# A change to a kernel

A Trainium2 kernel in raw Bass. Each change is traced through the code before it is run; then its result is given, and at the end why.

## The inputs

From the reference program:

~~~python
D_MODEL = 1024
BATCH = 1
SEQ = 1024
DEPTH = 2
SSM_WIDTH = D_MODEL // 2
SSM_GROUP = 16
SSM_GROUPS = SSM_WIDTH // SSM_GROUP
SSM_STATE = 64
DT_MIN = 1e-3
DT_MAX = 1e-1
N_HEADS = 8
QK_NOPE = 64
QK_ROPE = 32
QK_DIM = QK_NOPE + QK_ROPE
V_DIM = 64
Q_LORA = 256
KV_LORA = 128
ROPE_BASE = 10000.0
Q_BLOCK = 128
D_FF = -(-8 * D_MODEL // (3 * 256)) * 256
N_MOD = 6
EPS = 1e-6
IN_SIZES = (SSM_WIDTH, Q_LORA, KV_LORA, QK_ROPE, D_MODEL, D_MODEL)
IN_COLS = SSM_WIDTH + Q_LORA + KV_LORA + QK_ROPE + 2 * D_MODEL
kernel_name = "hybrid_s5_mla_adaln_trunk"
~~~

The reference program's inputs, by name, type and shape:

~~~text
x: float32 [1, 1024, 1024]
c: float32 [1, 1024]
positions: int32 [1, 1024]
w_ada: float32 [2, 1024, 6144]
b_ada: float32 [2, 6144]
norm1_g: float32 [2, 1024]
w_in: float32 [2, 1024, 2976]
ssm_a_re: float32 [2, 32, 64]
ssm_a_im: float32 [2, 32, 64]
ssm_log_dt: float32 [2, 32]
ssm_b_re: float32 [2, 32, 64, 16]
ssm_b_im: float32 [2, 32, 64, 16]
ssm_c_re: float32 [2, 32, 16, 64]
ssm_c_im: float32 [2, 32, 16, 64]
ssm_d: float32 [2, 512]
w_glu: float32 [2, 512, 512]
b_glu: float32 [2, 512]
w_a_out: float32 [2, 512, 1024]
q_norm_g: float32 [2, 256]
w_uq: float32 [2, 256, 768]
kv_norm_g: float32 [2, 128]
w_uk: float32 [2, 128, 512]
w_uv: float32 [2, 128, 512]
w_b_out: float32 [2, 512, 1024]
w_out: float32 [2, 1024, 1024]
norm2_g: float32 [2, 1024]
w_gate: float32 [2, 1024, 2816]
w_up: float32 [2, 1024, 2816]
w_down: float32 [2, 2816, 1024]
final_g: float32 [1024]
~~~

## The kernel

This version passes the check below. Parts that the changes do not touch are left out, as marked.

~~~python
from contextlib import ExitStack
import math
import numpy as np
import concourse.bass as bass
from concourse import mybir
from concourse.alu_op_type import AluOpType as ALU
ACT = mybir.ActivationFunctionType
F32 = mybir.dt.float32
F32R = mybir.dt.float32r
BF16 = mybir.dt.bfloat16
I32 = mybir.dt.int32
P = 128
# ... lines 13 to 27 left out
    def __init__(self, sem, per_layer, before=0):
        self.sem, self.per_layer, self.before = sem, per_layer, before
    def at(self, l, n):
        return l * self.per_layer + (n + self.before)
# ... lines 32 to 67 left out
def trunk(nc, x, c, positions, pos_q, row_consts, state_space, rope_const, w_ada, w_in, w_glu, w_a_out, w_uq, w_uk, w_uv,
# ... lines 69 to 71 left out
    KT = D // P
    TT = SEQ // P
    HALF = SEQ // 2
# ... lines 75 to 81 left out
    FT = w_gate.shape[2] // P
# ... lines 83 to 93 left out
    U_GLU = 32
    U_MERGE = 34
    U_OUT = 42
# ... lines 97 to 112 stand in the diff
    u_dram = nc.dram_tensor("u_scratch", (G, M, CH, NC), F32, kind="Internal").ap()
    y_dram = nc.dram_tensor("y_scratch", (G, M, CH, NC), F32, kind="Internal").ap()
    mask_dram = nc.dram_tensor("mask_scratch", (P, TT, SEQ), BF16, kind="Internal").ap()
# ... lines 116 to 119 left out
    with ctx:
# ... lines 121 to 137 left out
        mod = sb("mod", [P, 6, KT])
# ... lines 139 to 152 left out
        whi = sb("whi", [P, 2, 1024], F32R)
        wlo = sb("wlo", [P, 2, 1024], F32R)
# ... lines 155 to 265 left out
        blocks = sb("blocks", [P, 8, HALF])
# ... lines 267 to 278 left out
        hid_hi, hid_lo = (hid_hi_even, hid_hi_odd), (hid_lo_even, hid_lo_odd)
        place(0)
        e1_hi = sb("e1_hi", [P, 4, HALF], F32R)
# ... lines 282 to 287 left out
        e3_hi = sb("e3_hi", [P, 4, HALF], F32R)
# ... lines 289 to 306 left out
        half = sb("half", [P, SEQ])
# ... lines 308 to 312 left out
        ps = ctx.enter_context(nc.psum_tensor("ps", [P, 8, 512], F32))
# ... lines 314 to 316 left out
        def count(name, per_layer, before=0, credit=0):
            counter = Count(ctx.enter_context(nc.semaphore(name)), per_layer, before + credit)
            if credit:
                credits.append((counter, credit))
            return counter
# ... lines 322 to 421 left out
        glu_mul = count("glu_mul", 4, credit=1)
# ... lines 423 to 425 left out
        mg_free = count("mg_free", KT, credit=2)
# ... lines 427 to 430 left out
        wo_ev = count("wo_ev", KT + 2, credit=2)
        blocks_loaded = [count(f"block{s}_loaded", 16 * LAST) if s not in (0, 6) else
                         count(f"block{s}_loaded", 16 * FT) for s in (0, 1, 2, 3, 6, 7)]
        blocks_loaded[4:4] = (None, None)
# ... lines 435 to 442 stand in the diff
        e_hi = count("e_hi", 16)
# ... lines 444 to 450 stand in the diff
        hid_ready = count("hid_ready", 2 * FT)
        dn_mm = count("dn_mm", 6 * (LAST - 1) + 14)
        dn_ev = count("dn_ev", KT * (LAST + 1), credit=KT)
# ... lines 454 to 485 left out
        KR = kr_pieces()
        def block_number(f, name):
            if f == 1:
# ... lines 489 to 500 stand in the diff
        def block_view(tile, s, j=None):
            view = tile[:, s // 2, (s % 2) * HALF:(s % 2 + 1) * HALF]
            return view if j is None else view[:, j * P:(j + 1) * P]
        def block_hi_part(act, l, f, name, i=0):
            s, r = block_slot(f, name), RAW_SLOT[name]
# ... lines 506 to 512 stand in the diff
                act.wait_ge(slot_used[s].sem, slot_used[s].at(l, block_free(f, name)) + SLOT_STEP[s] * i)
            act.activation(block_view(whi, s), blocks[:, r, :], ACT.Copy).then_inc(block_hi.sem, 1)
        def block_lo_part(pool, l, f, name, i=0):
            s, r = block_slot(f, name), RAW_SLOT[name]
# ... lines 517 to 527 stand in the diff
                last = act.activation(dst(whi[:, s, :]), src(raw[:, s, :]), ACT.Copy)
            last.then_inc(w_hi_done.sem, 1)
        def split_lo(pool, l, n, q=0, pieces=PLAIN):
            s = n % 2
            pool.wait_ge(w_hi_done.sem, w_hi_done.at(l, n + 1) + 2 * q)
            for dst, src in pieces:
                last = pool.tensor_tensor(dst(wlo[:, s, :]), src(raw[:, s, :]), dst(whi[:, s, :].bitcast(F32)),
                                          ALU.subtract)
# ... lines 536 to 543 left out
        def products(pe, outs, w_h, w_l, xs, first, last):
            for o, (x_h, _) in zip(outs, xs):
                pe.matmul(o, w_h, x_h, start=first, stop=False)
            for o, (_, x_l) in zip(outs, xs):
                pe.matmul(o, w_h, x_l, start=False, stop=False)
            return [pe.matmul(o, w_l, x_h, start=False, stop=last) for o, (x_h, _) in zip(outs, xs)]
# ... lines 550 to 588 left out
        def half_cols(t):
            return slice(t * HALF, (t + 1) * HALF)
        def tile_products(pe, s, bank, hi, lo, kts, n_cols=P, col=0, first=True, last=True):
# ... lines 592 to 594 left out
            for wk, xk in kts:
                end = products(pe, [ps[:, bank, :], ps[:, bank + 1, :]], view_h[:, wk, col:col + P],
# ... lines 597 to 798 left out
                        rows = bass.ds((tile - 1 + name.endswith("END")) * P, P)
# ... lines 800 to 872 left out
        def _(pool):
# ... lines 874 to 886 left out
            for l in range(DEPTH):
# ... lines 888 to 1007 left out
                def e_lo_part(m, j):
                    wait(pool, e_hi, l, 4 * (m - 1) + j + 1)
                    value, hi, lo = ((t_late[:, j, :], e2_hi[:, j, :], e2_lo[:, j, :]),
                                     (t_late[:, 4 + j, :], e3_hi[:, j, :], e3_lo[:, j, :]),
                                     (t_low[:, j, :], h_hi[:, j, half_cols(1)], h_lo[:, j, half_cols(1)]))[m - 2]
                    pool.tensor_tensor(lo, value, hi.bitcast(F32), ALU.subtract).then_inc(e_ready.sem, 1)
# ... lines 1014 to 1020 stand in the diff
                for j in range(3):
                    e_lo_part(2, j)
                block_lo_part(pool, l, 1, "DN1")
                e_lo_part(2, 3)
# ... lines 1025 to 1041 stand in the diff
                    if k == 4 and l + 1 < DEPTH:
                        split_lo(pool, l + 1, U_U)
                    add_squares(l + 1, 0, 1, k)
        @block.tensor
        def _(pe):
            pe.wait_ge(pool_const.sem, 2)
            def mean_squares(l, o):
                occ, half = divmod(o, 2)
                wait(pe, sq_added[half], l, (KT - 1) * (occ + 1))
                for t in range(4 * half, 4 * half + 4):
                    last = pe.matmul(ps[:, 6, t:t + 1], sq_sum[:, t * P:(t + 1) * P], mean_col[:, :],
                                     start=True, stop=True)
                last.then_inc(sq_mm.sem, 1)
            def norm_scale(l, o):
                half = o % 2
                wait(pe, rstd_ready, l, o + 1)
                for t in range(4):
                    last = pe.matmul(ps[:, 4 + half, t * P:(t + 1) * P],
                                     rstd[:, 0, 4 * half + t:4 * half + t + 1].broadcast_to([P, P]), ident[:, 0:P],
                                     start=True, stop=True)
                last.then_inc(rb_mm.sem, 1)
            for half in range(2):
                if half:
                    wait(pe, std_ready, 0, 1)
                for k in range(KT):
                    pe.wait_ge(sq_ready[half].sem, k + 1)
                    for t in range(4):
# ... lines 1069 to 1071 left out
                        if t == 2 and k == KT - 1:
                            last.then_inc(sq_added[half].sem, 1)
                    if k == KT - 1:
                        last.then_inc(sq_mm.sem, 1)
                    elif k:
                        last.then_inc(sq_added[half].sem, 1)
                    if half and k == 3:
                        norm_scale(0, 0)
            for l in range(DEPTH):
                def u_products(k, steps):
# ... lines 1082 to 1084 left out
                    for ct, t in steps:
                        bank = U_BANK[ct][t]
                        if k == 0 and bank < 4:
                            wait(pe, dn_ev, l, bank - 3)
# ... lines 1089 to 1144 left out
                def s5_part(h):
                    b, part = divmod(h - S5_LAG[l], 4)
                    if 0 <= b < 8 and part != 2:
                        (batch_transposes, batch_states, None, batch_outputs)[part](b)
                def half_unit(u, b, half):
                    end = tile_products(pe, u % 2, b, h_hi, h_lo, [(k, k) for k in range(4 * half, 4 * half + 4)],
# ... lines 1151 to 1197 left out
                def queries(kind, i, t, bank):
# ... lines 1199 to 1201 left out
                    for k in range(2):
                        end = products(pe, [ps[:, bank, :]], w_h[:, k * P:(k + 1) * P], w_l[:, k * P:(k + 1) * P],
# ... lines 1204 to 1298 left out
                for a in range(2):
                    unit_ready(pe, l, U_GLU + a)
                    for kts in (Y_ORDER[:2], Y_ORDER[2:]) if a == 0 else (Y_ORDER,):
                        if a == 0:
                            wait(pe, y_ready, l, 2 if kts[0] == 0 else 4)
                        for nn in range(2):
                            if 2 * a + nn == 3:
                                wait(pe, o_sum, l, 4 * PAIRS)
                            for k in kts:
                                end = glu_products(a, nn, k)
                            if kts[-1] == Y_ORDER[-1]:
                                end[1].then_inc((glu_mm, unit_used)[nn].sem, 1)
                for t in range(KT):
# ... lines 1312 to 1320 left out
                    for k in range(4):
                        if t == 0:
                            wait(pe, yg_ready, l, k + 1)
                        end = tile_products(pe, j, 4 * j, yg_hi, yg_lo, [(k, k)], first=(k == 0), last=(k == 3))
                    end[1].then_inc(unit_used.sem, 1)
                for n in range(KT - 2):
                    unit_ready(pe, l, U_OUT + n)
                    wait(pe, wo_ev, l, n - 1)
                    for k in range(KT):
                        if n == 0:
                            wait(pe, mg_ready, l, KT if k == KT - 1 else KT - 1)
                        end = tile_products(pe, n % 2, 2 * (n % 2), mg_hi, mg_lo, [(k, k)],
                                            first=(k == 0), last=(k == KT - 1))
                    end[1].then_inc(unit_used.sem, 1)
# ... lines 1335 to 1357 left out
                def block_ready(f, name, i):
                    pe.wait_ge(block_lo.sem, block_lo.at(l, block_number(f, name) + 1) + 18 * i)
                def block_product(f, name, i, banks):
                    block_ready(f, name, i)
                    s, bank = block_slot(f, name), ps[:, banks + BANK[name], :]
                    opens, added = name in ("A11", "S1", "S2", "S3"), name in ("A12", "A22", "S4")
                    for j, (x_h, x_l) in enumerate(FACTORS[name]):
                        w_h, w_l = block_view(whi, s, j), block_view(wlo, s, j)
                        pe.matmul(bank, w_h, x_h, start=opens and j == 0, stop=False, skip_group_check=added)
                        pe.matmul(bank, w_h, x_l, start=False, stop=False, skip_group_check=added)
                        end = pe.matmul(bank, w_l, x_h, start=False, stop=(j == 3), skip_group_check=added)
                    end.then_inc(slot_used[s].sem, 1)
                def down_tiles(f, i, banks, tiles):
                    side = (f - 1) % 2
                    for d in tiles:
                        if d == 0:
                            pe.wait_ge(hid_ready.sem, hid_ready.at(l, 2 * f) + 4 * i)
                        if d % 4 == 0:
                            block_ready(f, "DN1" if d else "DN0", i)
                        s = block_slot(f, "DN1" if d >= 4 else "DN0")
                        if d >= 2:
                            pe.wait_ge(dn_ev.sem, dn_ev.at(l, KT * (f - 1) + d - 1) + 2 * KT * i)
                        b = banks + 2 * (d % 2)
                        end = products(pe, [ps[:, b, :], ps[:, b + 1, :]], block_view(whi, s, d % 4),
                                       block_view(wlo, s, d % 4),
                                       [(hid_hi[side][:, half_cols(t)], hid_lo[side][:, half_cols(t)]) for t in range(2)],
                                       True, True)
                        end[1].then_inc((slot_used[s] if d % 4 == 3 else dn_mm).sem, 1)
                def ffn_unit(f, i=0):
                    up_banks, down_banks = 4 * (f % 2), 4 - 4 * (f % 2)
                    pe.wait_ge(dn_ev.sem, dn_ev.at(l, KT * (f - 2) + 7) + 2 * KT * i)
                    block_product(f, "A11", i, up_banks)
                    if f == 2:
                        wait(pe, e1_ready, l, 4)
                    pe.wait_ge(dn_ev.sem, dn_ev.at(l, KT * (f - 1)) + 2 * KT * i)
# ... lines 1393 to 1402 stand in the diff
                    down_tiles(f, i, down_banks, (4, 5))
                    if f == 2:
                        wait(pe, e_ready, l, 12)
                    pe.wait_ge(c_sum.sem, c_sum.at(l, 5 * (f - 2) + 2) + 10 * i)
                    block_product(f, "A22", i, up_banks)
                    down_tiles(f, i, down_banks, (6, 7))
                    pe.wait_ge(c_sum.sem, c_sum.at(l, 5 * (f - 2) + 3) + 10 * i)
                    block_product(f, "S4", i, up_banks)
                def plain_part(name, t):
                    if t == 0:
                        block_ready(1, name, 0)
                    s, k = PLAIN_SLOT[name], 4 * (name in ("A12", "A22"))
                    bank = ps[:, 4 + t + 2 * (name in ("A21", "A22")), :]
                    for j in range(4):
                        w_h, w_l, cols_ = block_view(whi, s, j), block_view(wlo, s, j), half_cols(t)
                        pe.matmul(bank, w_h, h_hi[:, k + j, cols_], start=k + j == 0, stop=False)
                        pe.matmul(bank, w_h, h_lo[:, k + j, cols_], start=False, stop=False)
                        end = pe.matmul(bank, w_l, h_hi[:, k + j, cols_], start=False, stop=k + j == KT - 1)
                    if name == "A22":
                        end.then_inc(slot_used[3].sem, 1)
                    elif t:
                        end.then_inc(slot_used[s].sem, 3 if name == "A21" else 1)
                def plain_unit():
                    for name in ("A11", "A12"):
                        for t in range(2):
                            plain_part(name, t)
                    down_tiles(1, 0, 0, (0, 1))
                    plain_part("A21", 0)
                    down_tiles(1, 0, 0, (2, 3))
                    plain_part("A21", 1)
                    down_tiles(1, 0, 0, (4, 5))
# ... lines 1434 to 1484 stand in the diff
                            unit_ready(pe, l, U_FFN + w_i)
                        wait(pe, h_ready, l, KT * (2 + t) + k + 1)
                        last = tile_half(pe, w_i, 2 * w_i + t, t, h_hi, h_lo, k, k == 0, k == KT - 1)
                        if t and k == 3:
                            last.then_inc(slot_used[2 * w_i].sem, 1)
# ... lines 1490 to 1494 left out
                mean_squares(l, 3)
# ... lines 1496 to 1526 left out
        def _(act):
# ... lines 1528 to 1534 left out
            def square(l, occ, t, k, tile=None):
                wait(act, sq_added[t], l, (KT - 1) * occ + (max(k - 2, 1) if k >= 2 else 0))
                act.activation(sq_ring[:, 2 * t + k % 2, :], x_sb[:, k if tile is None else tile, half_cols(t)], ACT.Square)\
                    .then_inc(sq_ready[t].sem, 1)
            def norm_std(l, o):
                t = 4 * (o % 2)
                wait(act, sq_mm, l, o + 1)
                act.activation(std[:, 0, t:t + 4], ps[:, 6, t:t + 4], ACT.Sqrt, bias=eps_col[:, :])\
                    .then_inc(std_ready.sem, 1)
# ... lines 1544 to 1578 left out
            for l in range(DEPTH):
# ... lines 1580 to 1635 left out
                def s5_part(h):
                    b, part = divmod(h - S5_LAG[l], 4)
# ... lines 1638 to 1804 left out
                for part, tiles in enumerate((slice(0, 2), slice(2, KT))):
                    act.dma_start(x_sb[:, tiles, :], xs_dram[:, tiles, :]).then_inc(x_back[part].sem, 16)
                for n in range(KT - 2):
                    split_hi(act, l, U_OUT + n + 2)
                    wait(act, wo_ev, l, n + 1)
                    if n == 0:
                        for part in x_back:
                            wait(act, part, l, 16)
# ... lines 1813 to 1835 left out
                def e_hi_part(m, j):
# ... lines 1837 to 1842 left out
                    elif j == 0:
                        wait(act, slot_used[2], l, 4)
# ... lines 1845 to 1847 left out
                def first_silu(t):
# ... lines 1849 to 1851 left out
                    act.activation(s_half[:, t, :], ps[:, t, :], ACT.Silu).then_inc(silu_done.sem, 1)
                def plain_silu(t):
                    if t == 0:
                        wait(act, slot_used[1], l, 1)
                    wait(act, hid_ready, l, t + 1)
                    act.activation(s_half[:, t, :], ps[:, 4 + t, :], ACT.Silu).then_inc(silu_done.sem, 1)
                def hid_hi_part(f, t, i=0):
                    act.wait_ge(hid_mul.sem, hid_mul.at(l, 2 * f + t + 1) + 4 * i)
                    if t == 0 and f >= 2:
                        act.wait_ge(slot_used[3].sem, slot_used[3].at(l, 2 * f - 2) + 4 * i)
                    elif t == 0 and f == 1:
                        wait(act, e_ready, l, 12)
                    copy(hid_hi[f % 2][:, half_cols(t)], s_half[:, t, :]).then_inc(hid_hi_done.sem, 1)
                def gate_silu(f, i, up_banks):
                    act.wait_ge(slot_used[2].sem, slot_used[2].at(l, 3 * f - 1) + 6 * i)
# ... lines 1867 to 1873 stand in the diff
                    act.wait_ge(c_sum.sem, c_sum.at(l, 5 * (f - 2)) + 10 * i)
                    copy(c_part[:, 0, :], ps[:, up_banks, :]).then_inc(p1_copied.sem, 1)
                def ffn_unit(f, i=0):
                    up_banks = 4 * (f % 2)
                    p1_copy(f, i, up_banks)
# ... lines 1879 to 1890 stand in the diff
                for k in range(KT):
                    hidden_hi(l, 3, k)
                    if k == 4:
                        block_hi_part(act, l, 1, "A11")
                for name in ("A21", "A12"):
                    block_hi_part(act, l, 1, name)
                for t in range(2):
                    first_silu(t)
                block_hi_part(act, l, 1, "A22")
                for j in range(4):
                    e_hi_part(1, j)
                for t in range(2):
                    hid_hi_part(0, t)
                block_hi_part(act, l, 1, "DN0")
                for j in range(3):
                    e_hi_part(2, j)
                block_hi_part(act, l, 1, "DN1")
# ... lines 1908 to 1910 left out
                for t in range(2):
                    plain_silu(t)
# ... lines 1913 to 1921 stand in the diff
                with act.Fori(0, (LAST - 3) // 2) as i:
                    for f in (2, 3):
# ... lines 1924 to 1948 stand in the diff
                norm_rows(l + 1, 0)
                for k in range(3):
                    if l + 1 < DEPTH:
                        hidden_hi(l + 1, 0, k)
                    last_square(1, 5 + k)
                if l + 1 < DEPTH:
                    split_hi(act, l + 1, U_U + 1)
            norm_std(DEPTH, 1)
            norm_rows(DEPTH, 1)
        @block.vector
        def _(dve):
            def lo_of(out, value, hi):
                return dve.tensor_tensor(out, value, hi.bitcast(F32), ALU.subtract)
# ... lines 1962 to 1971 left out
            def ada_product(l, n, m, rows=ada_raw, factors=c_bc):
# ... lines 1973 to 1975 left out
                row_products(mod[:, m, k:k + 1], rows[:, k % 2, :], factors[:, :]).then_inc(ada_used.sem, 1)
            def modulation(l, n, m, bias):
                wait(dve, ada_used, l, KT * (n + 1))
                apart(dve)
                dve.tensor_tensor(mod[:, m, :], mod[:, m, :], bias, ALU.add).then_inc(mod_ready.sem, 1)
# ... lines 1981 to 2055 left out
            def hidden_scaled(l, o, k):
                cols_, n = half_cols(o % 2), h_number(o, k)
# ... lines 2058 to 2063 left out
            def hidden_lo(l, o, k):
                cols_, n = half_cols(o % 2), h_number(o, k)
# ... lines 2066 to 2077 left out
            for l in range(DEPTH):
# ... lines 2079 to 2216 left out
                t0, t1, t2 = (z_tmp[:, t, :, :] for t in range(3))
# ... lines 2218 to 2277 left out
                def head_sum(M):
                    i, m = divmod(M, 4)
                    rows, cols_ = slice(64 * (m // 2), 64 * (m // 2) + 64), half_cols(m % 2)
# ... lines 2281 to 2381 left out
                                dve.wait_ge(block_lo.sem, block_lo.at(l, block_number(f - 1, "S1") + 1) + 18 * i)
# ... lines 2383 to 2387 left out
                                dve.wait_ge(block_lo.sem, block_lo.at(l, block_number(f - 1, "S4") + 1) + 18 * i)
# ... lines 2389 to 2395 left out
                            dve.wait_ge(block_lo.sem, block_lo.at(l, block_number(f, "S2") + 1) + 18 * i)
                            sum_ = dve.tensor_tensor(s2, a12, s2, ALU.subtract)
                        sum_.then_inc(block_sum.sem, 1)
                def last_out(n, t):
                    x_tile = x_sb[:, n, half_cols(t)]
# ... lines 2401 to 2409 left out
                dve.tensor_tensor(sh_step[:, :], mod[:, 3, 4:KT], mod[:, 3, 0:4], ALU.subtract).then_inc(sh_ready.sem, 1)
# ... lines 2411 to 2427 left out
                def upper_sums(j):
# ... lines 2429 to 2431 left out
                    dve.scalar_tensor_tensor(t22, t22, shift, t_low[:, j, :], ALU.add, ALU.subtract).then_inc(e_sum.sem, 1)
# ... lines 2433 to 2435 left out
                def hid_product(f, t, factor, i=0):
                    dve.wait_ge(silu_done.sem, silu_done.at(l, 2 * f + t + 1) + 4 * i)
                    dve.tensor_tensor(s_half[:, t, :], s_half[:, t, :], factor, ALU.mult).then_inc(hid_mul.sem, 1)
                def hid_lo_part(f, t, i=0):
                    dve.wait_ge(hid_hi_done.sem, hid_hi_done.at(l, 2 * f + t + 1) + 4 * i)
                    lo_of(hid_lo[f % 2][:, half_cols(t)], s_half[:, t, :], hid_hi[f % 2][:, half_cols(t)])\
                        .then_inc(hid_ready.sem, 1)
                def down_part(f, banks, tiles, i=0):
                    for d in tiles:
                        if d % 4 < 3:
                            dve.wait_ge(dn_mm.sem, dn_mm.at(l, 6 * (f - 1) + d - d // 4 + 1) + 12 * i)
                        elif f == 1:
                            s = PLAIN_SLOT["DN1" if d == 7 else "DN0"]
                            dve.wait_ge(slot_used[s].sem, slot_used[s].at(l, 3 - s))
                        else:
                            dve.wait_ge(slot_used[3].sem, slot_used[3].at(l, 2 * (f - 1) + d // 4 + 1) + 4 * i)
                        dve.wait_ge(dn_ev.sem, dn_ev.at(l, KT * (f - 2) + d + 1) + 2 * KT * i)
                        dve.scalar_tensor_tensor(x_sb[:, d, :], pair(banks + 2 * (d % 2)), mod[:, 5, d:d + 1], x_sb[:, d, :],
                                                 ALU.mult, ALU.add).then_inc(dn_ev.sem, 1)
                t1, t3, u21 = (c_part[:, n, :] for n in range(3))
                def summed(f, n, i):
                    dve.wait_ge(c_sum.sem, c_sum.at(l, 5 * (f - 2) + n) + 10 * i)
                def sum_b(f, i, up_banks):
                    dve.wait_ge(slot_used[2].sem, slot_used[2].at(l, 3 * f) + 6 * i)
                    dve.tensor_tensor(t1, t1, ps[:, up_banks + 1, :], ALU.add).then_inc(c_sum.sem, 1)
                def sum_c_d(f, i, up_banks):
                    dve.wait_ge(slot_used[0].sem, slot_used[0].at(l, 2 * f + 1) + 4 * i)
                    summed(f, 1, i)
                    dve.tensor_tensor(t3, t1, ps[:, up_banks + 2, :], ALU.add).then_inc(c_sum.sem, 1)
                    summed(f, 2, i)
                    dve.tensor_tensor(t3, t3, ps[:, up_banks + 3, :], ALU.add).then_inc(c_sum.sem, 1)
                def up_first(f, i, up_banks):
                    dve.wait_ge(slot_used[1].sem, slot_used[1].at(l, 2 * f) + 4 * i)
                    dve.tensor_tensor(u21, t1, ps[:, up_banks + 2, :], ALU.add).then_inc(c_sum.sem, 1)
# ... lines 2470 to 2485 stand in the diff
                    block_sums(f + 1, SUMS[2:3], i)
                    up_first(f, i, up_banks)
                    down_part(f, down_banks, (6, 7), i)
                    hid_lo_part(f, 0, i)
                    gate_second(f, i, up_banks)
                    hid_product(f, 1, t3, i)
# ... lines 2492 to 2498 left out
                def first_low(j):
                    wait(dve, e_hi, l, j + 1)
                    lo_of(e1_lo[:, j, :], t_low[:, j, :], e1_hi[:, j, :]).then_inc(e1_ready.sem, 1)
# ... lines 2502 to 2504 left out
                    hid_lo_part(0, t)
                wait(dve, sh_ready, l, 1)
                wait(dve, e1_sum, l, 4)
# ... lines 2508 to 2518 stand in the diff
                hid_lo_part(1, 0)
                wait(dve, slot_used[3], l, 2)
                hid_product(1, 1, ps[:, 7, :])
                hid_lo_part(1, 1)
                apart(dve)
                with dve.Fori(0, (LAST - 3) // 2) as i:
                    for f in (2, 3):
# ... lines 2526 to 2532 stand in the diff
                        wait(dve, dn_mm, l, 6 * (LAST - 1) + n + 1 - (n > 11))
# ... lines 2534 to 2556 stand in the diff
                    hidden_scaled(l + 1, 0, 0)
                last_down(1, 5)
                if l + 1 < DEPTH:
                    hidden_lo(l + 1, 0, 0)
                last_down(1, 6)
                if l + 1 < DEPTH:
                    hidden_lo(l + 1, 0, 1)
                last_down(1, 7)
            def result(t, k):
                cols_ = half_cols(t)
                dve.scalar_tensor_tensor(fin[:, k, cols_], x_sb[:, k, cols_], cols[:, 0, ROW_FG + k:ROW_FG + k + 1],
                                         rb[:, cols_], ALU.mult, ALU.mult).then_inc(fin_t.sem, 1)
# ... lines 2569 to 2602 left out
~~~

## The check

Each version is built for the chip and then run in the instruction-level simulator with its race detector on. The run must end, and the outputs must be finite and agree with the reference within bounds. A version can fail by a data race, a semaphore race, a deadlock, NaN or inf, wrong values, a read of memory that it has not written, or a refusal by the build. The simulator fills memory that was never written with NaN and refuses most reads of bytes that still belong to an earlier tile. The race detector takes semaphore waits and drains, with what follows from them, as order. Queue order serves between TensorE's matmuls and transposes, except in the row-tile case below; on another engine it does not order a compute instruction's write after an earlier compute instruction's read, whatever the distance. It also counts as data races, when nothing orders them, two engines on one PSUM bank and 32-partition quadrant, reads included; two matmuls from different row tiles of one tiling mode into one bank and quadrant; and two Pool instructions in which different Q7 cores both read or both write the same 16 partitions, the cores being counted from each operand's start partition. A wait on an engine's compute instruction covers its earlier compute instructions. Most reads of SBUF or PSUM bytes last written under another tensor's name are refused, padding included.

## Change 1, to the kernel above

~~~diff
--- before.py
+++ after.py
@@ -97,16 +97,16 @@
     U_FFN = 50
     UNITS = U_FFN + 2
     LAST = FT - 1
-    BLOCKS = ("A11", "S1", "A12", "DN0", "S3", "A22", "S2", "DN1", "S4")
+    BLOCKS = ("A11", "S1", "A12", "DN0", "S3", "A22", "S2", "S4", "DN1")
     PLAIN_BLOCKS = ("A11", "A21", "A12", "A22", "DN0", "DN1")
-    LAST_BLOCKS = BLOCKS[:7] + ("DN0_END", "S4", "DN1", "DN1_END")
+    LAST_BLOCKS = ("A11", "S1", "A12", "S3", "A22", "DN0", "S2", "DN0_END", "DN1", "S4", "DN1_END")
     W_SLOT = {"A11": 0, "S3": 0, "S1": 1, "A22": 1, "A12": 2, "S2": 2, "S4": 2, "DN0": 3, "DN1": 3}
     PLAIN_SLOT = {"A11": 0, "A12": 1, "A21": 2, "A22": 3, "DN0": 0, "DN1": 1}
-    LAST_SLOT = W_SLOT | {"S4": 0, "DN0_END": 2, "DN1": 1, "DN1_END": 0}
+    TAIL_PLACE = {"DN0": 0, "DN1": 1, "DN0_END": 2, "DN1_END": 3}
+    TAIL_BANK = ((0, 1, 2, 3, 4, 5, 0, 1), (2, 3, 5, 7, 0, 1, 2, 3))
     RAW_SLOT = {"A11": 0, "A12": 1, "A21": 2, "S3": 2, "A22": 3, "S1": 4, "S2": 5, "S4": 5, "DN0": 6, "DN1": 7,
                 "DN0_END": 6, "DN1_END": 0}
     SUMS = ("S1", "S3", "S2", "S4")
-    TAIL_ORDER = (4, 5, 6, 7, 0, 1, 2, 3)
     assert UNITS % 2 == 0
     xs_dram = nc.dram_tensor("xs_scratch", (P, KT, SEQ), F32, kind="Internal").ap()
     gate_dram = nc.dram_tensor("gate_scratch", (2 * KT, P, SEQ), F32, kind="Internal").ap()
@@ -435,8 +435,8 @@
         block_sum = count("block_sum", 4 * (LAST - 1))
         block_hi = count("block_hi", 9 * LAST - 1)
         block_lo = count("block_lo", 9 * LAST - 1)
-        slot_used = [count("slot0_used", 2 * LAST + 2), count("slot1_used", 2 * LAST),
-                     count("slot2_used", 3 * LAST), count("slot3_used", 2 * (LAST - 1), credit=1)]
+        slot_used = [count("slot0_used", 2 * LAST + 1), count("slot1_used", 2 * LAST),
+                     count("slot2_used", 3 * LAST + 1), count("slot3_used", 2 * (LAST - 1), credit=1)]
         tail_used = count("tail_used", 2)
         e1_sum = count("e1_sum", 4)
         e_sum = count("e_sum", 12)
@@ -444,7 +444,7 @@
         e1_ready = count("e1_ready", 4)
         e_ready = count("e_ready", 12)
         p1_copied = count("p1_copied", LAST - 1)
-        c_sum = count("c_sum", 5 * (LAST - 1), credit=5)
+        c_sum = count("c_sum", 5 * (LAST - 1) + 1, credit=5)
         silu_done = count("silu_done", 2 * FT)
         hid_mul = count("hid_mul", 2 * FT)
         hid_hi_done = count("hid_hi_done", 2 * FT)
@@ -489,12 +489,10 @@
                 return PLAIN_BLOCKS.index(name)
             return 9 * (f - 1) - 3 + (LAST_BLOCKS if f == LAST else BLOCKS).index(name)
         def block_slot(f, name):
-            return {1: PLAIN_SLOT, LAST: LAST_SLOT}.get(f, W_SLOT)[name]
+            return (PLAIN_SLOT if f == 1 else W_SLOT)[name]
         def block_free(f, name):
             if f == 1:
                 return {"A11": 1, "A21": 1, "DN0": 2, "DN1": 1}[name]
-            if f == LAST and name in ("S4", "DN0_END", "DN1", "DN1_END"):
-                return {"S4": 2 * f + 1, "DN0_END": 3 * f, "DN1": 2 * f, "DN1_END": 2 * f + 2}[name]
             return {"A11": 2 * f - 1, "S1": 2 * f - 2, "A12": 3 * f - 2, "DN0": 2 * f - 2, "S3": 2 * f, "A22": 2 * f - 1,
                     "S2": 3 * f - 1, "DN1": 2 * f - 1, "S4": 3 * f}[name]
         SLOT_STEP = (4, 4, 6, 4)
@@ -506,7 +504,7 @@
             if name in SUMS:
                 act.wait_ge(block_sum.sem, block_sum.at(l, 4 * (f - 2) + SUMS.index(name) + 1) + 8 * i)
             else:
-                act.wait_ge(blocks_loaded[r].sem, blocks_loaded[r].at(l, 16 * (f + (name in ("DN0_END", "DN1_END")))) + 32 * i)
+                act.wait_ge(blocks_loaded[r].sem, blocks_loaded[r].at(l, 16 * f) + 32 * i)
             if f == 1 and name in ("A12", "A22"):
                 act.wait_ge(unit_used.sem, unit_used.at(l, U_FFN + 1 + (name == "A22")))
             else:
@@ -517,11 +515,24 @@
             pool.wait_ge(block_hi.sem, block_hi.at(l, block_number(f, name) + 1) + 18 * i)
             pool.tensor_tensor(block_view(wlo, s), blocks[:, r, :], block_view(whi, s).bitcast(F32), ALU.subtract)\
                 .then_inc(block_lo.sem, 1)
+        def tail_hi_part(act, l, name):
+            r, j = RAW_SLOT[name], TAIL_PLACE[name]
+            act.wait_ge(blocks_loaded[r].sem, blocks_loaded[r].at(l, 16 * (LAST + name.endswith("END"))))
+            act.wait_ge(slot_used[1].sem, slot_used[1].at(l, 2 * LAST - 1))
+            act.activation(e1_hi[:, j, :], blocks[:, r, :], ACT.Copy).then_inc(block_hi.sem, 1)
+        def tail_lo_part(pool, l, name):
+            r, j = RAW_SLOT[name], TAIL_PLACE[name]
+            pool.wait_ge(block_hi.sem, block_hi.at(l, block_number(LAST, name) + 1))
+            pool.wait_ge(slot_used[0].sem, slot_used[0].at(l, 2 * LAST + 1))
+            pool.tensor_tensor(e3_hi[:, j, :], blocks[:, r, :], e1_hi[:, j, :].bitcast(F32), ALU.subtract)\
+                .then_inc(block_lo.sem, 1)
         def split_hi(act, l, n, q=0, pieces=PLAIN):
             s = n % 2
             act.wait_ge(raw_loaded[s].sem, raw_loaded[s].at(l, 32 * (n // 2 + 1)) + 32 * q)
-            if l and n < 2:
-                act.wait_ge(tail_used.sem, tail_used.at(l, n - 1))
+            if l and n == 0:
+                act.wait_ge(slot_used[1].sem, slot_used[1].at(l - 1, 2 * LAST))
+            elif l and n == 1:
+                act.wait_ge(slot_used[2].sem, slot_used[2].at(l - 1, 3 * LAST + 1))
             elif l or n:
                 act.wait_ge(unit_used.sem, unit_used.at(l, n - 1) + 2 * q)
             for dst, src in pieces:
@@ -1014,7 +1025,7 @@
                 def unit_lows(f, i=0):
                     for name in BLOCKS[4:]:
                         block_lo_part(pool, l, f, name, i)
-                    for name in BLOCKS[:4]:
+                    for name in BLOCKS[:3 if f == LAST - 1 else 4]:
                         block_lo_part(pool, l, f + 1, name, i)
                 for name in PLAIN_BLOCKS[:5]:
                     block_lo_part(pool, l, 1, name)
@@ -1025,17 +1036,23 @@
                 for j in range(4):
                     e_lo_part(3, j)
                 block_lo_part(pool, l, 2, "A11")
-                for j in range(4):
+                for j in range(2):
                     e_lo_part(4, j)
-                for name in BLOCKS[1:4]:
+                block_lo_part(pool, l, 2, "S1")
+                for j in range(2, 4):
+                    e_lo_part(4, j)
+                for name in ("A12", "DN0"):
                     block_lo_part(pool, l, 2, name)
                 apart(pool)
                 with pool.Fori(0, (LAST - 3) // 2) as i:
                     for f in (2, 3):
                         unit_lows(f, i)
                 unit_lows(LAST - 1)
-                for name in LAST_BLOCKS[4:]:
-                    block_lo_part(pool, l, LAST, name)
+                for name in LAST_BLOCKS[3:]:
+                    if name in TAIL_PLACE:
+                        tail_lo_part(pool, l, name)
+                    else:
+                        block_lo_part(pool, l, LAST, name)
                 for k in range(1, KT):
                     add_squares(l + 1, 0, 0, k)
                 for k in range(1, KT if l + 1 < DEPTH else KT - 1):
@@ -1393,10 +1410,11 @@
                     block_product(f, "S1", i, up_banks)
                     pe.wait_ge(p1_copied.sem, p1_copied.at(l, f - 1) + 2 * i)
                     block_product(f, "A12", i, up_banks)
-                    down_tiles(f, i, down_banks, range(4))
+                    down_tiles(f, i, down_banks, (0, 1))
                     if f == 2:
                         wait(pe, e_ready, l, 4)
                     block_product(f, "S2", i, up_banks)
+                    down_tiles(f, i, down_banks, (2, 3))
                     if f == 2:
                         wait(pe, e_ready, l, 8)
                     block_product(f, "S3", i, up_banks)
@@ -1434,51 +1452,67 @@
                     plain_part("A22", 0)
                     down_tiles(1, 0, 0, (6, 7))
                     plain_part("A22", 1)
-                def tail_products(half, n, d, part):
-                    name = f"DN{d // 4}" + ("", "_END")[part]
-                    s, hid = LAST_SLOT[name], 1 - LAST % 2 if part == 0 else LAST % 2
-                    return products(pe, [ps[:, n % 4, :]], block_view(whi, s, d % 4), block_view(wlo, s, d % 4),
-                                    [(hid_hi[hid][:, half_cols(half)], hid_lo[hid][:, half_cols(half)])],
-                                    part == 0, part == 1)[0]
+                def tail_products(half, d, part):
+                    j, hid = TAIL_PLACE[f"DN{d // 4}" + ("", "_END")[part]], 1 - LAST % 2 if part == 0 else LAST % 2
+                    cols_ = slice((d % 4) * P, (d % 4 + 1) * P)
+                    end = products(pe, [ps[:, TAIL_BANK[half][d], :]], e1_hi[:, j, cols_], e3_hi[:, j, cols_],
+                                   [(hid_hi[hid][:, half_cols(half)], hid_lo[hid][:, half_cols(half)])],
+                                   part == 0, part == 1)[0]
+                    if part:
+                        end.then_inc((tail_used if half and d % 4 == 3 else dn_mm).sem, 1)
+                def bank_evicted(n):
+                    pe.wait_ge(dn_ev.sem, dn_ev.at(l, KT * (LAST - 1) + n + 1))
                 def last_unit():
+                    sums = 5 * (LAST - 2)
                     pe.wait_ge(dn_ev.sem, dn_ev.at(l, KT * (LAST - 2) + 7))
                     block_product(LAST, "A11", 0, 4)
                     pe.wait_ge(dn_ev.sem, dn_ev.at(l, KT * (LAST - 1)))
                     block_product(LAST, "S1", 0, 4)
                     pe.wait_ge(p1_copied.sem, p1_copied.at(l, LAST - 1))
                     block_product(LAST, "A12", 0, 4)
+                    block_product(LAST, "S3", 0, 4)
                     block_product(LAST, "S2", 0, 4)
-                    block_product(LAST, "S3", 0, 4)
+                    pe.wait_ge(c_sum.sem, c_sum.at(l, sums + 1))
+                    block_product(LAST, "A22", 0, 4)
                     pe.wait_ge(hid_ready.sem, hid_ready.at(l, 2 * LAST))
                     block_ready(LAST, "DN0", 0)
-                    for d in range(3):
-                        tail_products(0, d, d, 0)
-                    pe.wait_ge(c_sum.sem, c_sum.at(l, 5 * (LAST - 2) + 2))
-                    block_product(LAST, "A22", 0, 4)
-                    tail_products(0, 3, 3, 0)
-                    pe.wait_ge(c_sum.sem, c_sum.at(l, 5 * (LAST - 2) + 3))
-                    block_product(LAST, "S4", 0, 4)
+                    for d in range(4):
+                        tail_products(0, d, 0)
+                    block_ready(LAST, "DN1", 0)
+                    pe.wait_ge(silu_done.sem, silu_done.at(l, 2 * LAST + 1))
+                    tail_products(0, 4, 0)
+                    pe.wait_ge(c_sum.sem, c_sum.at(l, sums + 4))
+                    tail_products(0, 5, 0)
                     pe.wait_ge(hid_ready.sem, hid_ready.at(l, 2 * LAST + 1))
                     block_ready(LAST, "DN0_END", 0)
                     for d in range(4):
-                        tail_products(0, d, d, 1).then_inc(dn_mm.sem, 1)
-                    for half in range(2):
-                        if half:
-                            pe.wait_ge(hid_ready.sem, hid_ready.at(l, 2 * LAST + 2))
-                        for t in range(KT if half else 4):
-                            n, d = (8 + t, TAIL_ORDER[t]) if half else (4 + t, 4 + t)
-                            pe.wait_ge(dn_ev.sem, dn_ev.at(l, KT * (LAST - 1) + n - 3))
-                            if n == 4:
-                                block_ready(LAST, "DN1", 0)
-                            tail_products(half, n, d, 0)
-                            if n == 4:
-                                block_ready(LAST, "DN1_END", 0)
-                            end = tail_products(half, n, d, 1)
-                            end.then_inc((tail_used if half and t % 4 == 3 else dn_mm).sem, 1)
-                            if half and t == 2:
-                                mean_squares(l + 1, 0)
-                            if half and t == 4:
-                                norm_scale(l + 1, 0)
+                        tail_products(0, d, 1)
+                    block_ready(LAST, "DN1_END", 0)
+                    for d in (4, 5):
+                        tail_products(0, d, 1)
+                    for d in (6, 7):
+                        bank_evicted(d - 6)
+                        for part in range(2):
+                            tail_products(0, d, part)
+                    pe.wait_ge(c_sum.sem, c_sum.at(l, sums + 2))
+                    block_product(LAST, "S4", 0, 4)
+                    for d, before in enumerate((2, 3, 5, None, 6, 7)):
+                        if before is None:
+                            pe.wait_ge(c_sum.sem, c_sum.at(l, sums + 6))
+                        else:
+                            bank_evicted(before)
+                        tail_products(1, d, 0)
+                    mean_squares(l + 1, 0)
+                    pe.wait_ge(hid_ready.sem, hid_ready.at(l, 2 * LAST + 2))
+                    for d in range(3):
+                        tail_products(1, d, 1)
+                    norm_scale(l + 1, 0)
+                    for d in range(3, 6):
+                        tail_products(1, d, 1)
+                    for d in (6, 7):
+                        bank_evicted(d + 2)
+                        for part in range(2):
+                            tail_products(1, d, part)
                 def first_up(w_i, t, ks):
                     for k in ks:
                         if k == 0 and t == 0:
@@ -1867,7 +1901,7 @@
                     act.wait_ge(hid_ready.sem, hid_ready.at(l, 2 * f - 1) + 4 * i)
                     act.activation(s_half[:, 0, :], ps[:, up_banks, :], ACT.Silu).then_inc(silu_done.sem, 1)
                 def second_silu(f, i):
-                    act.wait_ge(c_sum.sem, c_sum.at(l, 5 * (f - 1)) + 10 * i)
+                    act.wait_ge(c_sum.sem, c_sum.at(l, 5 * (f - 1) + (f == LAST)) + 10 * i)
                     act.activation(s_half[:, 1, :], s_half[:, 1, :], ACT.Silu).then_inc(silu_done.sem, 1)
                 def p1_copy(f, i, up_banks):
                     act.wait_ge(slot_used[0].sem, slot_used[0].at(l, 2 * f) + 4 * i)
@@ -1879,12 +1913,12 @@
                     for name in ("S3", "A22", "S2"):
                         block_hi_part(act, l, f, name, i)
                     gate_silu(f, i, up_banks)
-                    for name in ("DN1", "S4"):
+                    for name in ("S4", "DN1"):
                         block_hi_part(act, l, f, name, i)
                     for name in ("A11", "S1"):
                         block_hi_part(act, l, f + 1, name, i)
                     hid_hi_part(f, 0, i)
-                    for name in ("A12", "DN0"):
+                    for name in ("A12", "DN0")[:1 if f == LAST - 1 else 2]:
                         block_hi_part(act, l, f + 1, name, i)
                     second_silu(f, i)
                     hid_hi_part(f, 1, i)
@@ -1913,9 +1947,9 @@
                 block_hi_part(act, l, 2, "A11")
                 for j in range(4):
                     e_hi_part(4, j)
+                block_hi_part(act, l, 2, "S1")
                 hid_hi_part(1, 0)
-                for name in ("S1", "A12"):
-                    block_hi_part(act, l, 2, name)
+                block_hi_part(act, l, 2, "A12")
                 hid_hi_part(1, 1)
                 block_hi_part(act, l, 2, "DN0")
                 apart(act)
@@ -1924,25 +1958,29 @@
                         ffn_unit(f, i)
                 ffn_unit(LAST - 1)
                 p1_copy(LAST, 0, 4)
-                for name in ("S3", "A22", "S2"):
+                for name in ("S3", "A22"):
                     block_hi_part(act, l, LAST, name)
+                tail_hi_part(act, l, "DN0")
+                block_hi_part(act, l, LAST, "S2")
                 gate_silu(LAST, 0, 4)
-                for name in ("DN0_END", "S4", "DN1"):
-                    block_hi_part(act, l, LAST, name)
+                for name in ("DN0_END", "DN1"):
+                    tail_hi_part(act, l, name)
+                block_hi_part(act, l, LAST, "S4")
+                tail_hi_part(act, l, "DN1_END")
                 hid_hi_part(LAST, 0)
-                block_hi_part(act, l, LAST, "DN1_END")
-                second_silu(LAST, 0)
-                hid_hi_part(LAST, 1)
                 def last_square(t, k):
                     wait(act, dn_ev, l, KT * (LAST - 1 + t) + k + 1)
-                    square(l + 1, 0, t, k, TAIL_ORDER[k] if t else k)
+                    square(l + 1, 0, t, k)
+                for k in range(6):
+                    last_square(0, k)
+                second_silu(LAST, 0)
+                last_square(0, 6)
+                hid_hi_part(LAST, 1)
+                last_square(0, 7)
                 table(ACT.Sqrt)
-                for k in range(KT):
-                    last_square(0, k)
-                for k in range(3):
+                norm_std(l + 1, 0)
+                for k in range(4):
                     last_square(1, k)
-                norm_std(l + 1, 0)
-                last_square(1, 3)
                 if l + 1 < DEPTH:
                     split_hi(act, l + 1, U_U)
                 last_square(1, 4)
@@ -2470,16 +2508,14 @@
                     summed(f, 4, i)
                     hid_product(f, 0, u21, i)
                 def gate_second(f, i, up_banks):
-                    if f == LAST:
-                        dve.wait_ge(slot_used[0].sem, slot_used[0].at(l, 2 * f + 2))
-                    else:
-                        dve.wait_ge(slot_used[2].sem, slot_used[2].at(l, 3 * f + 1) + 6 * i)
+                    dve.wait_ge(slot_used[2].sem, slot_used[2].at(l, 3 * f + 1) + 6 * i)
                     dve.tensor_tensor(s_half[:, 1, :], t1, ps[:, up_banks + 3, :], ALU.add).then_inc(c_sum.sem, 1)
                 def ffn_unit(f, i=0):
                     up_banks, down_banks = 4 * (f % 2), 4 - 4 * (f % 2)
-                    down_part(f, down_banks, range(4), i)
+                    down_part(f, down_banks, (0, 1), i)
                     block_sums(f, ("S4",), i)
                     sum_b(f, i, up_banks)
+                    down_part(f, down_banks, (2, 3), i)
                     block_sums(f + 1, SUMS[:2], i)
                     sum_c_d(f, i, up_banks)
                     down_part(f, down_banks, (4, 5), i)
@@ -2508,11 +2544,10 @@
                 for j in range(2):
                     upper_sums(j)
                 for j in range(2):
-                    down_part(1, 0, (j,))
+                    down_part(1, 0, (2 * j, 2 * j + 1))
                     upper_sums(2 + j)
-                down_part(1, 0, (2, 3))
+                down_part(1, 0, (4, 5))
                 block_sums(2, SUMS[:3])
-                down_part(1, 0, (4, 5))
                 wait(dve, slot_used[3], l, 1)
                 hid_product(1, 0, ps[:, 6, :])
                 down_part(1, 0, (6, 7))
@@ -2526,7 +2561,7 @@
                         ffn_unit(f, i)
                 ffn_unit(LAST - 1)
                 def last_down(t, k):
-                    n, d = 8 * t + k, TAIL_ORDER[k] if t else k
+                    n, d = 8 * t + k, k
                     if t and k % 4 == 3:
                         wait(dve, tail_used, l, k // 4 + 1)
                     else:
@@ -2534,23 +2569,30 @@
                     if t == 0:
                         wait(dve, dn_ev, l, KT * (LAST - 2) + d + 1)
                     x_tile = x_sb[:, d, half_cols(t)]
-                    dve.scalar_tensor_tensor(x_tile, ps[:, n % 4, :], mod[:, 5, d:d + 1], x_tile, ALU.mult, ALU.add)\
+                    dve.scalar_tensor_tensor(x_tile, ps[:, TAIL_BANK[t][k], :], mod[:, 5, d:d + 1], x_tile, ALU.mult, ALU.add)\
                         .then_inc(dn_ev.sem, 1)
                 block_sums(LAST, ("S4",))
-                sum_b(LAST, 0, 4)
-                sum_c_d(LAST, 0, 4)
+                dve.wait_ge(slot_used[0].sem, slot_used[0].at(l, 2 * LAST + 1))
+                dve.tensor_tensor(t3, t1, ps[:, 6, :], ALU.add).then_inc(c_sum.sem, 1)
+                summed(LAST, 1, 0)
+                dve.tensor_tensor(t3, t3, ps[:, 7, :], ALU.add).then_inc(c_sum.sem, 1)
+                dve.wait_ge(slot_used[2].sem, slot_used[2].at(l, 3 * LAST))
+                summed(LAST, 2, 0)
+                dve.tensor_tensor(t3, t3, ps[:, 5, :], ALU.add).then_inc(c_sum.sem, 1)
+                dve.tensor_tensor(t1, t1, ps[:, 5, :], ALU.add).then_inc(c_sum.sem, 1)
+                summed(LAST, 4, 0)
                 up_first(LAST, 0, 4)
                 hid_lo_part(LAST, 0)
+                for k in range(KT):
+                    last_down(0, k)
                 gate_second(LAST, 0, 4)
-                last_down(0, 0)
                 hid_product(LAST, 1, t3)
-                last_down(0, 1)
                 hid_lo_part(LAST, 1)
-                for k in range(2, KT):
-                    last_down(0, k)
-                for k in range(4):
+                for k in range(2):
                     last_down(1, k)
                 norm_inverse(l + 1, 0)
+                for k in range(2, 4):
+                    last_down(1, k)
                 last_down(1, 4)
                 if l + 1 < DEPTH:
                     wait(dve, a1_ready, l + 1, 0)
~~~

### Trace

1. Inventory, in diff order.
- Block tables: `BLOCKS` swaps S4 and DN1, and `LAST_BLOCKS` is reordered. `TAIL_PLACE` and `TAIL_BANK` are new. `LAST_SLOT` and `TAIL_ORDER` go.
- Counts: slot0 becomes 2·LAST+1, slot2 3·LAST+1, c_sum 5·(LAST-1)+1.
- `block_slot`, `block_free` and `block_hi_part` lose their LAST cases.
- `tail_hi_part` and `tail_lo_part` put tail weights in `e1_hi` and `e3_hi`. `split_hi` for n = 0, 1 waits on slot1 and slot2 of the earlier layer.
- Pool: block orders and the LAST loop.
- PE: the `down_tiles` split, `tail_products`, `last_unit`.
- ACT: `second_silu` count, block order, tail squares.
- DVE: `gate_second`, the `ffn_unit` order, unit-1 sums, `last_down` banks, and the open-coded sums of the last unit.

2. Constants. D_FF = 11·256 = 2816, so FT = 22 and LAST = 21. Fori runs 9 trips, f = 2..19; then come unit 20 and unit 21. For f = 21 `up_banks` is 4.

3. Do the slot counts close?
- Slot0: unit 1 gives 3 (the first-unit increment, A11, DN0), f = 2..21 give 2 each: 43 = 2·21+1.
- Slot1: 2 + 40 = 42.
- Slot2: 1 + 3 for unit 1, then 20·3 = 60, giving 64 = 3·21+1.
- Slot3: 1 + 19·2 = 39, plus the credit, 40.

All agree with the declarations.

4. Does block numbering match issue order? For f = 21 ACT issues A11, S1 and A12 (`[:1 if f == LAST - 1 else 2]`). Then come S3, A22, DN0, S2, DN0_END, DN1, S4, DN1_END. That is `LAST_BLOCKS`, 11 entries from 177, ending at 188 = 9·21−1. Pool follows `LAST_BLOCKS[3:]`. In the middle, ACT's S3, A22, S2, S4, DN1 equals `BLOCKS[4:]`. Consistent.

5. Are `e1_hi` and `e3_hi` free when the tail overwrites them? `tail_hi_part` waits slot1 ≥ 41, which is S1 of unit 21 (40 before it). `tail_lo_part` waits slot0 ≥ 43, which is S3 of unit 21. `FACTORS` is left out. The waits `e1_ready` before S1 and `e_ready` 8 before S3, with 4 sufficing for S2, indicate e1 for S1 and e3 for S3. Which tensors share those bytes in the next layer is also left out; nothing printed objects.

6. `split_hi` at l = 1: n = 0 needs slots 0 and 1 free; it waits slot1 = 42, A22, which PE issues after S3. n = 1 waits slot2 = 64, S4. Both close.

7. Middle units. `sum_b` waits slot2 ≥ 3f, which is S2, now issued after tiles 0 and 1. DVE evicts tiles 0 and 1 first, then does `sum_b`, then tiles 2 and 3, in step with PE. Then S3 feeds `sum_c_d`, and c_sum 2 frees A22. No cycle appears. In unit 2, S1's high part waits for `block_sums(2, SUMS[:3])`, which DVE reaches after `down_part(1, 0, (4, 5))`; the plain PE unit needs no e_ready, so that ends too.

8. Tail PSUM banks. A11/A12 use bank 4, S2 bank 5, S3/A22 bank 6, S1/S4 bank 7. PE waits c_sum sums+1 before A22 (bank 6 read), sums+2 before S4 (bank 7 read), sums+4 before tile 5 in bank 5, silu_done before tile 4 in bank 4, and sums+6 before half 1 tile 3 in bank 7. Half 1 tiles 0, 1, 2, 4, 5 wait evictions 2, 3, 5, 6, 7 of banks 2, 3, 5, 0, 1; tiles 6 and 7 wait evictions 8 and 9 of banks 2 and 3. These agree with `TAIL_BANK`.

9. c_sum in the last unit, counted by hand. Let sums = 5·19 = 95. The DVE increments are:
- `t3 = t1 + ps[6]`: 1
- `t3 += ps[7]`: 2, after `summed(LAST, 1, 0)`
- `t3 += ps[5]`: 3, after `summed(LAST, 2, 0)`
- `t1 += ps[5]`: 4
- `u21 = t1 + ps[6]` in `up_first`: 5
- `gate_second`: 6

The total is 101 for the layer, matching the declaration. `second_silu` waits 5·20+1 = 101, so it was adapted. The write of t1 at 4 follows the read at 1, which `summed(LAST, 1, 0)` covers.

10. Was `up_first` adapted likewise? Its body reads: `dve.tensor_tensor(u21, t1, ps[:, up_banks + 2, :], ALU.add).then_inc(c_sum.sem, 1)`, then `summed(f, 4, i)`, then `hid_product(f, 0, u21, i)`. In an ordinary unit, `sum_b` is 1, `sum_c_d` is 2 and 3, and this add is 4, so `summed(f, 4, i)` waits for u21. In unit 21 the add is number 5. The wait is for 95+4, which `summed(LAST, 4, 0)` met already, before the add was issued. So it no longer waits for the u21 write.

11. Does another wait cover u21? `hid_product` waits `silu_done.at(l, 2 * f + t + 1)`, that is `gate_silu(LAST)` on ACT. That silu waits slot_used[2] at 3f−1 (A12) and hid_ready at 2f−1; it depends on neither A22 nor c_sum 5. No `apart` stands between. The add waits `slot_used[1]` for A22, but that orders its start, not its end.

12. Does queue order suffice on VectorE? The Trainium skill's Vector engine page says the pipeline drain does not make a same-engine read-after-write safe. The check takes only waits and drains as order off TensorE. The u21 add and the multiply `s_half[:, 0, :] *= u21` are adjacent, over the same 512 columns of `c_part[:, 2, :]`. This is an unordered write and read of SBUF, in the first layer and on every schedule.

13. Remaining places, briefly. `hid_product(LAST, 1, t3)` reads t3 from increment 3, covered by the wait for 4. `gate_second` reads t1 from increment 4, covered too, and its slot2 wait at 64 is S4. PE needs hid_ready 2·LAST+1 for DN0_END; that needs `hid_hi_part(LAST, 0)` after S4's and DN1_END's high parts, whose slots and sums come earlier. No cycle is found.

14. Weighing. Counts, banks and slots close; the tail's progress looks live. The off-by-one wait in `up_first` for f = LAST is certain and is met in layer 0, before any output is compared. The forecast is a data race on `u21` between the two DVE instructions.

Verdict before the run: it fails with a data race (chance of passing: 5 in 100).

### Result

The version failed with a data race.

~~~text
RaceCondition: Single-core race (core 0)
READ(c_part_142) without proper synchronization with prior op WRITE(c_part_142) which is DVE instruction #1326, but this READ is only synchronized with DVE instructions through #1325.
Prior Instruction I-19165 : DVE TensorTensor wait:S[slot1_used]>=42 out=[dt.float32@c_part_142_set+1024:[[1536, 128], [1, 512]]] in=[dt.float32@c_part_142_set:[[1536, 128], [1, 512]], dt.float32@ps_set+3072:[[4096, 128], [1, 512]]] op=AluOpType.add  update:S[c_sum]++1
Current Instruction I-19168 : DVE TensorTensor wait:S[silu_done]>=43 out=[dt.float32@s_half_153_set:[[1024, 128], [1, 512]]] in=[dt.float32@s_half_153_set:[[1024, 128], [1, 512]], dt.float32@c_part_142_set+1024:[[1536, 128], [1, 512]]] op=AluOpType.mult  update:S[hid_mul]++1
  Fil
~~~

## Trying a fix

Steps 10 to 12 found it. I-19165, DVE #1326, writes `u21` (c_part +1024) after slot1_used 42; I-19168 reads it after silu_done 43, synchronized only through #1325. `up_first` must wait for c_sum increment 5 when f is LAST, still 4 elsewhere.

~~~diff
--- before.py
+++ after.py
@@ -2506,5 +2506,5 @@
                     dve.wait_ge(slot_used[1].sem, slot_used[1].at(l, 2 * f) + 4 * i)
                     dve.tensor_tensor(u21, t1, ps[:, up_banks + 2, :], ALU.add).then_inc(c_sum.sem, 1)
-                    summed(f, 4, i)
+                    summed(f, 4 + (f == LAST), i)
                     hid_product(f, 0, u21, i)
                 def gate_second(f, i, up_banks):
~~~

In unit 21 the wait becomes 95 + 5, the increment of the `u21` add itself, so the multiply follows the finished write. That add's own wait, A22 on slot1, does not depend on the multiply, so no cycle arises. Ordinary units keep 4, and no count changes. The remaining risk is a second fault later in the tail or at the layer boundary, where buffers and waits are partly left out; the printed orders close. Chance of passing: 80 in 100.

The patched version passed the check.

The run confirms that waiting for the fifth increment in unit 21 removes the reported race and that nothing else in the check objects; the patched version was not run on a chip. The patch cures the fault: it orders the multiply after the add whose result it reads, and no more. It gives up only the unordered start of that multiply. All of the change's new order stays, and ordinary units still wait for 4.

## Why change 1 failed

The deciding rule is the check's: on VectorE, only waits and drains order a read after a write. Before the change, `sum_b` and `sum_c_d` gave three increments, the `u21` add was the fourth, and the wait for four covered it. The Trainium skill's VectorE page says that the pipeline drain does not make such a read safe, and it gives measured stale reads of a per-partition scalar and of the tail of a tile just written. This version was not run on a chip, so wrong values there are a risk and not a shown result.

The trace in hindsight. Steps 9 and 10 decided it by counting `c_sum` and finding the `u21` add fifth against a wait for four; step 11 ruled out `silu_done`.

Step 3 is false at slot3: "1 + 19·2 = 39, plus the credit, 40". `plain_part` increments slot3 for A22 on both t, so a layer gives 2 + 38 = 40 without the credit.

Steps 5 and 8 rested on the left-out `FACTORS` and `BANK`, and step 5 left sharing of bytes in the next layer open. The patched version keeps those lines and passed, so the check raised nothing there.

To carry over. When a unit gains a counted step, recount every later wait on that semaphore, including those inside shared helpers whose text did not change: here `second_silu` was adjusted and `up_first` was not.
